# A change to a kernel

A Trainium2 kernel in Tile for eight cores. Each change is traced through the code before it is run; then its result is given, and at the end why.

## The inputs

From the reference program:

~~~python
D_MODEL = 1024
BATCH = 1
SEQ = 1024
DEPTH = 2
N_MIXERS = 2
N_S5_LAYERS = (DEPTH + 1) // 2
N_ATTN_LAYERS = DEPTH // 2
N_META = 16
GRID_W = 64
HEAD_DIM = 64
N_Q_HEADS = D_MODEL // HEAD_DIM
N_KV_HEADS = N_Q_HEADS // 4
Q_PER_KV = N_Q_HEADS // N_KV_HEADS
QKV_WIDTH = (N_Q_HEADS + 2 * N_KV_HEADS) * HEAD_DIM
QUERY_BLOCK = 128
ROPE_THETA = 10000.0
ROPE_AXIS_DIM = HEAD_DIM // 2
QK_EPS = 1e-6
S5_GROUP_CH = 16
S5_GROUPS = D_MODEL // S5_GROUP_CH
S5_STATE = 64
S5_DT_MIN = 1e-3
S5_DT_MAX = 1e-1
D_FF = -(-8 * D_MODEL // (3 * 256)) * 256
LN_EPS = 1e-5
DEEPNORM_ALPHA = (2.0 * DEPTH) ** 0.25
DEEPNORM_BETA = (8.0 * DEPTH) ** -0.25
kernel_name = "hybrid_s5_gqa_deepnorm_encoder"
~~~

The reference program's inputs, by name, type and shape, before any split over the cores:

~~~text
x: bfloat16 [1, 1024, 1024]
meta_tokens: bfloat16 [16, 1024]
s5_lambda_re: bfloat16 [1, 2, 64, 64]
s5_lambda_im: bfloat16 [1, 2, 64, 64]
s5_log_dt: bfloat16 [1, 2, 64]
s5_b_re: bfloat16 [1, 2, 64, 64, 16]
s5_b_im: bfloat16 [1, 2, 64, 64, 16]
s5_c_re: bfloat16 [1, 2, 64, 16, 64]
s5_c_im: bfloat16 [1, 2, 64, 16, 64]
s5_d: bfloat16 [1, 1024]
s5_w_glu: bfloat16 [1, 1024, 1024]
s5_w_out: bfloat16 [1, 1024, 1024]
attn_w_qkv: bfloat16 [1, 1024, 1536]
attn_q_gain: bfloat16 [1, 64]
attn_k_gain: bfloat16 [1, 64]
attn_w_out: bfloat16 [1, 1024, 1024]
ffn_w_gate: bfloat16 [2, 1024, 2816]
ffn_w_up: bfloat16 [2, 1024, 2816]
ffn_w_down: bfloat16 [2, 2816, 1024]
ln_gain: bfloat16 [2, 2, 1024]
ln_bias: bfloat16 [2, 2, 1024]
~~~

## The kernel

This version passes the check below. Parts that the changes do not touch are left out, as marked.

~~~python
import contextlib
import math
import numpy as np
import concourse.bass as bass
import concourse.tile as tile
from concourse import mybir
from concourse.libnrt import PhysicalAddress, get_dma_mask_from_physical, logical_to_physical_core_id
F32 = mybir.dt.float32
I32 = mybir.dt.int32
BF = mybir.dt.bfloat16
FP = mybir.dt.float16
AF = mybir.ActivationFunctionType
ALU = mybir.AluOpType
AX = mybir.AxisListType
ENG = mybir.EngineType
LNEXP = "natural_log_exp_and_others"
ALL8 = ("core_a", "core_b", "hbm")
GROUPS = [list(range(8))]
D = 1024
NT = 130
ALPHA = float((2.0 * 2) ** 0.25)
MAGIC = 12582912.0
TWO_PI = 6.283185
LN_EPS = 1e-5
QK_EPS = 1e-6
NCH = 130
def input_shard_spec():
    return {
        "s5_lambda_re": (None, None, ALL8, None),
        "s5_lambda_im": (None, None, ALL8, None),
        "s5_log_dt": (None, None, ALL8),
        "s5_b_re": (None, None, ALL8, None, None),
        "s5_b_im": (None, None, ALL8, None, None),
        "s5_c_re": (None, None, ALL8, None, None),
        "s5_c_im": (None, None, ALL8, None, None),
        "s5_d": (None, ALL8),
    }
def _rope_table():
    rows = np.repeat(np.arange(16), 64).astype(np.float32)
    cols = np.tile(np.arange(64), 16).astype(np.float32)
    inv = (10000.0 ** (-np.arange(0, 32, 2, dtype=np.float32) / np.float32(32))).astype(np.float32)
    ar, ac = rows[:, None] * inv[None], cols[:, None] * inv[None]
    cos = np.concatenate([np.cos(ar), np.cos(ar), np.cos(ac), np.cos(ac)], 1)
    sin = np.concatenate([-np.sin(ar), np.sin(ar), -np.sin(ac), np.sin(ac)], 1)
    return np.concatenate([cos, sin], 1).astype(np.float32)
def _const_table():
    fwd_b, bwd_b = 7 - np.arange(8), np.arange(8)
    fwd_c, bwd_c = np.arange(9), 8 - np.arange(9)
    kk = np.stack([np.concatenate([fwd_b, fwd_c]), np.concatenate([bwd_b, bwd_c])])
    kk = np.repeat(kk[:, None, :], 4, 1).reshape(-1)
    row = np.concatenate([kk, np.arange(NCH)]).astype(np.float32)
    return np.concatenate([np.eye(128, dtype=np.float32), np.tile(row[None], (128, 1))], 1)
class K:
    pass
def kernel(tc, ins, outs):
    nc = tc.nc
    S = K()
    S.tc, S.nc, S.ins = tc, nc, ins
    consts = nc.inline_tensor(_const_table(), name="consts_tab")
    rope = nc.inline_tensor(_rope_table(), name="rope_tab")
    with (
        tc.sbuf_pool(name="wp", bufs=18) as wp,
        tc.sbuf_pool(name="cp", bufs=1) as cp,
        tc.manual_schedule(engines={ENG.Pool, ENG.Activation, ENG.DVE, ENG.PE, ENG.SP}),
        contextlib.ExitStack() as stack,
    ):
        S.wp, S.cp = wp, cp
        S.npp = 0
        def open_ps():
            S.npp += 1
            S.pst = contextlib.ExitStack()
            S.pp = S.pst.enter_context(tc.psum_pool(name="pp%d" % S.npp, bufs=8))
        def close_ps():
            S.pst.close()
        def ps(shape, dt=F32):
            return S.pp.tile(shape, dt, tag="ps", name="ps")
        def warm(n, p=None):
            p = ps([128, 512]) if p is None else p
            for _ in range(n):
                nc.tensor.matmul(p[:, 0:512], S.ones[:], S.wrm[:], start=True, stop=True, skip_group_check=True)
        S.ps, S.open_ps, S.close_ps, S.warm = ps, open_ps, close_ps, warm
        open_ps()
        stack.callback(close_ps)
        cst = cp.tile([128, 128 + 8 * 17 + NCH], F32, name="cst")
        s5 = K()
        s5.lam = cp.tile([8, 3, 128], BF, name="lam")
        s5.ldt = cp.tile([8, 2], BF, name="ldt")
# ... lines 88 to 94 left out
        xrow = cp.tile([128, D], BF, name="xrow")
        nc.sync.dma_start(out=xrow[:], in_=ins["x"][0, bass.ds(pid * 128, 128), :])
        mrow = cp.tile([2, D], BF, name="mrow")
        nc.sync.dma_start(out=mrow[:], in_=ins["meta_tokens"][bass.ds(pid * 2, 2), :])
        csr = cp.tile([128, 128], F32, name="csr")
        nc.sync.dma_start(out=csr[:], in_=rope[bass.ds(pid * 128, 128), :])
        lnr = cp.tile([64, 128], BF, name="lnr")
        nc.sync.dma_start(out=lnr[0:32, :], in_=ins["ln_gain"][:, :, :].rearrange("i j (n p) -> (i j n) p", p=128))
        nc.sync.dma_start(out=lnr[32:64, :], in_=ins["ln_bias"][:, :, :].rearrange("i j (n p) -> (i j n) p", p=128))
        qkg = cp.tile([128, 2, 64], BF, name="qkg")
        nc.sync.dma_start(out=qkg[:, 0, :], in_=ins["attn_q_gain"][0, :].partition_broadcast(128))
        nc.sync.dma_start(out=qkg[:, 1, :], in_=ins["attn_k_gain"][0, :].partition_broadcast(128))
        S.idf = cst[:, 0:128]
        idb = cp.tile([128, 128], BF, name="idb")
        idh = cp.tile([128, 128], FP, name="idh")
        def make_ident():
            nc.vector.tensor_copy(idb[:], S.idf)
            nc.vector.tensor_copy(idh[:], S.idf)
        S.make_ident = make_ident
        ones = cp.tile([128, 128], BF, name="ones")
        nc.gpsimd.memset(ones[:], 1.0 / D)
        S.wrm = cp.tile([128, 512], BF, name="wrm")
        nc.gpsimd.memset(S.wrm[:].bitcast(I32), 0)
        cb = cp.tile([128, 4], F32, name="cb")
# ... lines 119 to 121 left out
        nc.gpsimd.memset(cb[:, 3:4], LN_EPS / (ALPHA * ALPHA))
        S.cb, S.idb, S.idh, S.ones, S.cst = cb, idb, idh, ones, cst
        W = weight_stream(S)
        w_glu = [W.cols(ins["s5_w_glu"][0], 256 * i, 256) for i in range(4)]
        w_so = [W.cols(ins["s5_w_out"][0], 256 * i, 256) for i in range(4)]
        wg0, wu0 = [], []
        def gate_up0(a, b):
            for i in range(a, b):
                wg0.append(W.cols(ins["ffn_w_gate"][0], 256 * i, 256))
                wu0.append(W.cols(ins["ffn_w_up"][0], 256 * i, 256))
        gate_up0(0, 4)
        gT = s5_mixer(S, s5)
        gate = cp.tile([128, 8], BF, name="gate0")
        nc.sync.dma_start(out=gate[:], in_=gT[:, 0, 0:8])
        gate_up0(4, 11)
        S.lnp = cp.tile([128, 64], F32, name="lnp")
# ... lines 138 to 140 left out
        xT = cp.tile([128, 8, NT], F32, name="xT")
# ... lines 142 to 151 left out
        st3 = cp.tile([128, 2, 6], F32, name="st3")
        gp3 = stack.enter_context(tc.sbuf_pool(name="gp3", bufs=1))
        g3 = gp3.tile([128, 2, D], BF, name="g3")
        x3 = gp3.tile([128, D], FP, name="x3")
        h3f = gp3.tile([128, 8, 128], FP, name="h3f")
        with (
            tc.sbuf_pool(name="fmp", bufs=1) as fm,
            tc.sbuf_pool(name="atp", bufs=1) as ap,
        ):
            S.cp = fm
            def at(shape, dt, name, bufs=1):
                return ap.tile(shape, dt, name=name, tag=name, bufs=bufs)
            att = attn_setup(S, csr, qkg, at)
            S.warm(4)
            z = fm.tile([128, 8, NT], BF, name="z")
            for b in range(3):
# ... lines 168 to 172 left out
                th = fm.tile([128, 3, NT], FP, name="th", bufs=2)
# ... lines 174 to 176 left out
            def evict1(r, p, sl):
                nc.vector.scalar_tensor_tensor(r, p, 0.5, xT[:, sl], ALU.mult, ALU.add)
# ... lines 179 to 182 left out
            nc.scalar.preload_act_table_set(LNEXP)
            for i, (nm, l) in enumerate((("ln_gain", 1), ("ln_bias", 1))):
                nc.sync.dma_start(out=g3[:, i, :], in_=ins[nm][1, l, :].partition_broadcast(128))
            w_kv = [W.part(ins["attn_w_qkv"][0], 512 * i, 4, 1024, 512) for i in range(2)]
            w_q = [[W.part(ins["attn_w_qkv"][0], 512 * i, 4, 512 * j, 512) for i in range(2)] for j in range(2)]
            def evict2(r, p, sl):
                nc.vector.scalar_tensor_tensor(r, h1[:, sl], ALPHA, p, ALU.mult, ALU.add)
            h2 = proj_ln(S, lambda n, k: wd0[k // 2][:, k % 2, n * 128:(n + 1) * 128], hid, 22, evict2, 1)
            wg1, wu1, w_ao = [], [], []
            def later_weights():
                w_ao.extend(W.rows(ins["attn_w_out"][0], 256 * i, 2) for i in range(4))
                for i in range(11):
                    wg1.append(W.cols(ins["ffn_w_gate"][1], 256 * i, 256))
                    wu1.append(W.cols(ins["ffn_w_up"][1], 256 * i, 256))
            attention(S, att, at, x3, h3f, st3, h2, w_kv, w_q, w_ao, later_weights)
            wd1 = [W.rows(ins["ffn_w_down"][1], 256 * i, 2) for i in range(11)]
        with tc.sbuf_pool(name="fin", bufs=1) as fn:
            S.cp = fn
            oall = fn.tile([128, 4, 8, 256], BF, name="oall")
# ... lines 202 to 205 left out
            st4 = fn.tile([128, 2, 6], F32, name="st4")
            r4 = []
            for hf in range(2):
                p = ps([128, 512])
                for n in range(4):
                    nc.tensor.matmul(p[:, n * 128:(n + 1) * 128], h3f[:, hf * 4 + n, :], idh[:], start=(n == 0), stop=False, skip_group_check=True)
                for k in range(22):
                    nc.tensor.matmul(p[:], hid1[:, k, :], wd1[k // 2][:, k % 2, hf * 512:(hf + 1) * 512], start=False, stop=(k == 21), skip_group_check=True)
                nc.vector.bn_stats(st4[:, hf, :], p[:])
                r4.append(p)
            mv, nmr, rs = ln_scale(S, st4, 3)
            xo = fn.tile([128, D], FP, name="xo")
            ob = fn.tile([128, 4, 256], BF, name="ob")
# ... lines 219 to 223 left out
            with tc.collective(replica_groups=GROUPS, shared_outs=[oall[:]], sems=4) as cc:
                for arm in tc.SwitchCoreId([ENG.Pool], n=512):
                    rank = arm.logical % 8
                    to = logical_to_physical_core_id(arm.logical - rank, arm.node_id_4, trn_type="TRN2")
                    pa = PhysicalAddress.from_phys(to, node_id=arm.node_id_4)
                    mask = get_dma_mask_from_physical(arm.pa.phys, to)
                    for q in range(4):
                        cc.remote_dma(oall[:, q, rank], ob[:, q], remote_sem=cc.sems[q], pid=pa.pnc, routing_id=pa.rid, dma_engine_mask=mask)
                    if rank == 0:
                        total = sum(
# ... lines 234 to 240 left out
def weight_stream(S):
    nc, wp = S.nc, S.wp
    class Stream:
        def new(self):
            return wp.tile([128, 2048], BF, tag="w", name="w")
        def cols(self, w, c0, n):
            t = self.new()[:].rearrange("p (k c) -> p k c", k=8)
            nc.sync.dma_start(out=t, in_=w[:, c0:c0 + n].rearrange("(k p) c -> p k c", p=128))
            return t
        def rows(self, w, r0, nk):
            t = self.new()[:].rearrange("p (k c) -> p k c", k=nk)
            nc.sync.dma_start(out=t, in_=w[r0:r0 + 128 * nk, :].rearrange("(k p) c -> p k c", p=128))
            return t
        def part(self, w, r0, nk, c0, n):
            t = self.new()[:].rearrange("p (k c) -> p k c", k=nk)
            nc.sync.dma_start(out=t, in_=w[r0:r0 + 128 * nk, c0:c0 + n].rearrange("(k p) c -> p k c", p=128))
            return t
    return Stream()
def load_s5(S, s, pid):
    nc, ins, cp = S.nc, S.ins, S.cp
    s.xc = cp.tile([128, 8, 128], BF, name="xc")
    nc.sync.dma_start(out=s.xc[:], in_=ins["x"][0, :, bass.ds(pid * 128, 128)].rearrange("(j t) c -> j t c", t=8))
    s.xm = cp.tile([2, 8, 128], BF, name="xm")
    nc.sync.dma_start(out=s.xm[:], in_=ins["meta_tokens"][:, bass.ds(pid * 128, 128)].rearrange("(j t) c -> j t c", t=8))
    s.b = cp.tile([128, 2, 8, 16], BF, name="bload")
    for i, nm in enumerate(("s5_b_re", "s5_b_im")):
        nc.scalar.dma_start(out=s.b[:, i, :, :], in_=ins[nm][0].rearrange("d (gp g2) n c -> (g2 n) (d gp) c", g2=2))
    s.c = cp.tile([128, 2, 2, 2, 64], BF, name="cload")
    for i, nm in enumerate(("s5_c_re", "s5_c_im")):
        for dup in range(2):
            nc.sync.dma_start(out=s.c[:, i, :, dup, :], in_=ins[nm][0].rearrange("d g c n -> (g c) d n"))
    s.d = cp.tile([8, 16], BF, name="dload")
    nc.scalar.dma_start(out=s.d[:], in_=ins["s5_d"][0].rearrange("(g c) -> g c", c=16))
    return s
def s5_mixer(S, s):
    nc, tc, cp, ps = S.nc, S.tc, S.cp, S.ps
    V, A, G, T = nc.vector, nc.scalar, nc.gpsimd, nc.tensor
    gT = cp.tile([128, 8, NT], BF, name="gT")
    gs = cp.tile([128, 8, NT], BF, name="gs")
    with tc.sbuf_pool(name="s5p", bufs=1) as sp:
        def t(shape, dt, name, tag=None, bufs=1):
            return sp.tile(shape, dt, name=name, tag=tag or name, bufs=bufs)
# ... lines 283 to 300 left out
        lr, li, dt = (t([128, 8], F32, n) for n in ("lr", "li", "dt"))
        A.activation(dt[:], p[:, 2, :], AF.Exp)
        V.tensor_copy(lr[:], p[:, 0, :])
        V.tensor_copy(li[:], p[:, 1, :])
# ... lines 305 to 309 left out
        def bc(a, n):
            return a.unsqueeze(2).to_broadcast([128, 8, n])
        ke = t([128, 8, 17], F32, "ke")
        tt(ke[:], bc(ea[:], 17), kk, ALU.mult)
        mag = t([128, 8, 17], F32, "mag")
        m8 = t([128, 8], F32, "m8")
        A.activation(m8[:], ea[:], AF.Exp, scale=8.0)
        A.activation(mag[:], ke[:], AF.Exp)
        A.preload_act_table_set("trig_and_small")
        ts(r1[:], f1[:], MAGIC, MAGIC, ALU.add, ALU.subtract)
        tt(f1[:], f1[:], r1[:], ALU.subtract)
        def frac_steps(base, mult, shape, name):
            ang, rr = (t(shape, F32, name + x) for x in "ab")
            yield ang, rr
            eng = G if name == "jt" else V
            eng.tensor_tensor(ang[:], base, mult, ALU.mult)
            ts(rr[:], ang[:], MAGIC, MAGIC, ALU.add, ALU.subtract)
            yield
            eng.tensor_tensor(ang[:], ang[:], rr[:], ALU.subtract)
            ts(rr[:].bitcast(I32), ang[:].bitcast(I32), 0x7FFFFFFF, None, ALU.bitwise_and)
            yield
        fs = frac_steps(bc(f1[:], 17), kk, [128, 8, 17], "pt")
        pf, pa = next(fs)
        next(fs)
        next(fs)
        psn, pcs = t([128, 8, 17], F32, "psn"), t([128, 8, 17], F32, "pcs")
        A.activation(psn[:], pf[:], AF.Sin, scale=TWO_PI)
        A.activation(pcs[:], pa[:], AF.Sin, scale=-TWO_PI, bias=S.cb[:, 0:1])
        f8, r8 = t([128, 8], F32, "f8"), t([128, 8], F32, "r8")
        ts(f8[:], f1[:], 8.0, None, ALU.mult)
# ... lines 340 to 349 left out
        xmg = t([2, 8, 16, 8], BF, "xmg")
        A.copy(xmg[:], s.xm[:].rearrange("j s (g c) -> j g c s", c=16))
        bx = t([128, 2, 8, 16, 8], BF, "bx")
        for i in range(2):
# ... lines 354 to 390 left out
        dcol = t([128, 8], F32, "dcol")
        A.copy(dcol[:], p[:])
        dd = t([128, 8, 128], BF, "dd")
        for q in range(2):
            p = ps([128, 4, NCH], BF)
            for i in range(4):
                g = q * 4 + i
                T.transpose(p[:, i, 0:2], xmg[:, g].rearrange("j c s -> j (c s)"), S.idb[0:2, 0:2])
                T.transpose(p[:, i, 2:NCH], xg[:, g].rearrange("j c s -> j (c s)"), S.idb[:])
            A.copy(u[:, q * 4:q * 4 + 4, :], p[:])
        csb = t([128, 2, 8, 16], BF, "csb")
        for i in range(2):
# ... lines 403 to 409 left out
        for i, src in enumerate((prb, pib)):
            A.copy(prx[:, i], src[:].rearrange("p q k -> p (q k)").unsqueeze(2).to_broadcast([128, 72, 16]))
        m8t = t([128, 8, NCH], F32, "m8t")
        A.copy(m8t[:, :, 1:NCH], bc(m8[:], NCH - 1))
        def bq(a, n):
            return a.unsqueeze(2).to_broadcast([128, 8, 16, n])
        bw = t([128, 2, 8, 16, 8], BF, "bw")
        xs = [t([128, 8, 16, 8], BF, "bwx%d" % i, "bwx%d" % (i % 2)) for i in range(4)]
        ys = [t([128, 8, 9, 16], BF, "cwx%d" % i) for i in range(4)]
        def cmul(eng, o, i, j):
            eng.tensor_tensor(ys[o][:], prx[:, i].rearrange("p (q k) c -> p q k c", k=9), csb[:, j].unsqueeze(2).to_broadcast([128, 8, 9, 16]), ALU.mult)
        wt = t([128, 2, 8, 128], BF, "wt")
        wps = []
        def wtr(c):
            p = ps([128, 8, 128], BF)
            for q in range(8):
                T.transpose(p[:, q, :], bw[:, c, q].rearrange("p a b -> p (a b)"), S.idb[:])
            wps.append(p)
# ... lines 428 to 437 left out
        A.activation(tsn[:], jf[:], AF.Sin, scale=TWO_PI)
        A.copy(wt[:, 0], wps[0][:])
        A.activation(tcs[:], ja[:], AF.Sin, scale=-TWO_PI, bias=S.cb[:, 0:1])
        G.memset(m8t[:, :, 0:1], 0.0)
# ... lines 442 to 455 left out
        for d in range(2):
            vs = []
            for c in range(2):
                v = t([128, 4, NCH], BF, "v", "v", 4)
                for gq in range(2):
                    p = ps([128, 2, NCH])
                    for i in range(2):
                        gp = gq * 2 + i
                        for g2 in range(2):
                            g = gp * 2 + g2
                            rhs = u[:, g, :] if d == 0 else u[:, g, ::-1]
                            T.matmul(p[g2 * 64:g2 * 64 + 64, i, :], wt[:, c, d * 4 + gp, g2 * 64:g2 * 64 + 64], rhs, start=True, stop=True, skip_group_check=True)
                    A.copy(v[:, gq * 2:gq * 2 + 2, :], p[:])
                vs.append(v)
            vall.append(vs)
# ... lines 471 to 476 left out
        for d in range(2):
            vs = vall[d]
            sl = slice(d * 4, d * 4 + 4)
            for c in range(2):
# ... lines 481 to 487 left out
                tt(w[:, c, sl], x[:], y[:], ALU.subtract if c else ALU.add)
                if d == 0 and c == 0:
                    for g2 in range(2):
                        hs = slice(g2 * 64, g2 * 64 + 64)
                        tt(cw[hs, 1, :, :, g2, :], ys[2][hs], ys[3][hs], ALU.subtract)
                V.tensor_tensor_scan(ws[:, c, sl].rearrange("p q j -> p (q j)"), m8t[:, sl].rearrange("p q j -> p (q j)"), w[:, c, sl].rearrange("p q j -> p (q j)"), 0.0, ALU.mult, ALU.add)
            for i, (c, tab) in enumerate(((0, tcs), (1, tns), (1, tcs), (0, tsn))):
                o = pst[i]
                dst = o[:, 0:4, 2:132] if d == 0 else o[:, 4:8, 130:0:-1]
                (G if i == 3 or (d == 0 and i == 2) else V).tensor_tensor(dst, ws[:, c, sl], tab[:, sl], ALU.mult)
        for g in range(8):
            A.activation(dd[:, g], S.idb[:], AF.Copy, scale=dcol[:, g:g + 1])
        pq = [ps([128, 4, 8, 16]) for _ in range(2)]
        for c in range(2):
            for gp in range(4):
                for sidx in range(8):
                    for d in range(2):
                        for g2 in range(2):
# ... lines 506 to 510 left out
                            else:
                                rhs, o = cw[hs, c, q, 8 - sidx:9, g2, :], pq[g2][:, gp, 0:sidx + 1, :]
                            T.matmul(o, lhsT, rhs, start=(gp == 0 and sidx == 0 and c == 0 and d == 0), stop=False, skip_group_check=True)
        for gp in range(4):
            for g2 in range(2):
                T.matmul(pq[g2][:, gp].rearrange("p t c -> p c t"), S.idb[:], dd[:, gp * 2 + g2], start=False, stop=(gp == 3), skip_group_check=True)
        for g2 in range(2):
            A.copy(tp[:, :, g2, :, g2, :], pq[g2][:])
        gtok = gs[:, :, 0:128].rearrange("p s (j t) -> p t s j", t=8)
        gmet = gs[:, :, 128:NT].rearrange("p (j h) m -> p h j m", j=2)
        py = [ps([128, 2, NCH]) for _ in range(4)]
        yg = [t([128, 2, NCH], BF, "yg%d" % gp) for gp in range(4)]
        def yscan(gp, d):
            for k4 in range(4):
                for tg in range(2):
                    q = d * 4 + gp
                    k0 = tg * 4 + 1 - d
                    lhsT = cw[:, k4 // 2, q, k0:k0 + 4].rearrange("p k g c -> p (k g c)")
                    rhs = pst[k4][:, q, 1:131] if d == 0 else pst[k4][:, q, 2:132]
                    T.matmul(py[gp][:, tg, :], lhsT, rhs, start=(d == 0 and k4 == 0 and tg == 0), stop=(d == 1 and k4 == 3), skip_group_check=True)
        for gp in range(4):
            yscan(gp, 0)
        for gp in range(4):
            for g2 in range(2):
                for tg in range(2):
                    T.matmul(py[gp][:, tg, :], tp[:, gp, g2, tg * 4:tg * 4 + 4].rearrange("p k g c -> p (k g c)"), u[:, gp * 2 + g2, :], start=False, stop=False, skip_group_check=True)
        for gp in range(4):
            yscan(gp, 1)
            A.activation(yg[gp][:], py[gp][:], AF.Gelu)
            hs = slice(gp * 32, gp * 32 + 32)
            for i in range(4):
                src = yg[gp][i * 32:i * 32 + 32]
                (V.tensor_copy if i < 3 else A.copy)(gtok[hs, i::4], src[:, :, 2:NCH].rearrange("p a (s j) -> p a s j", s=8))
                G.tensor_copy(gmet[hs, i // 2::2, :, i % 2], src[:, :, 0:2])
        with tc.collective(replica_groups=GROUPS, shared_outs=[gT[:]], sems=1) as cc:
            (ra,) = cc.sems
            i1 = cc.remote_dma_broadcast_einops(gT[:], gs[:], remote_sem=ra, rearrange="R p S f -> S p R f")
            cc.wait_inc(ra, i1, acquire=[gT[:]])
    return gT
def proj_ln(S, wsel, src, nk, evict, idx):
    nc, cp, ps = S.nc, S.cp, S.ps
    V, A, T = nc.vector, nc.scalar, nc.tensor
    r = cp.tile([128, 8, NT], FP, name="rr", tag="rr", bufs=1)
    rq = cp.tile([128, 8, NT], BF, name="rq", tag="rq", bufs=1)
    st = ps([128, 2, NT])
    pieces = ((0, 3), (3, 6), (6, 7), (7, 8))
    def stats(a, b):
        for n in range(a, b):
            T.matmul(st[:, 0], S.ones[:], r[:, n], start=(n == 0), stop=(n == 7), skip_group_check=True)
            T.matmul(st[:, 1], S.ones[:], rq[:, n], start=False, stop=(n == 7), skip_group_check=True)
    for j, (a, b) in enumerate(pieces):
        p = ps([128, 3, NT])
# ... lines 563 to 569 left out
    stats(*pieces[-1])
    S.warm(9)
    msq = cp.tile([128, NT], F32, name="msq", tag="msq", bufs=1)
    var = cp.tile([128, NT], F32, name="var", tag="var", bufs=1)
    rs = cp.tile([128, NT], FP, name="rsd", tag="rsd", bufs=1)
    x = cp.tile([128, 8, NT], FP, name="xn", tag="xn", bufs=1)
    h = cp.tile([128, 8, NT], FP, name="hf", tag="hf", bufs=2)
    mean = cp.tile([128, NT], FP, name="mean", tag="mean", bufs=1)
    A.activation(msq[:], st[:, 0], AF.Square)
    A.copy(mean[:], st[:, 0])
    V.tensor_tensor(var[:], st[:, 1], msq[:], ALU.subtract)
    A.activation(var[:], var[:], AF.Ln, bias=S.cb[:, 1:2])
    A.activation(rs[:], var[:], AF.Exp, scale=-0.5)
    for c in range(2):
        V.tensor_tensor(x[:, c * 4:c * 4 + 4], r[:, c * 4:c * 4 + 4], mean[:].unsqueeze(1).to_broadcast([128, 4, NT]), ALU.subtract)
    for c in range(2):
        V.tensor_tensor(x[:, c * 4:c * 4 + 4], x[:, c * 4:c * 4 + 4], rs[:].unsqueeze(1).to_broadcast([128, 4, NT]), ALU.mult)
        for k in range(c * 4, c * 4 + 4):
            g, bb = S.lnp[:, idx * 8 + k:idx * 8 + k + 1], S.lnp[:, 32 + idx * 8 + k:33 + idx * 8 + k]
            if k in (3, 6, 7):
                A.activation(h[:, k], x[:, k], AF.Identity, scale=g, bias=bb)
            else:
                V.tensor_scalar(h[:, k], x[:, k], g, bb, ALU.mult, ALU.add)
    return h
def ln_scale(S, st, eps):
    nc, cp = S.nc, S.cp
    V, A = nc.vector, nc.scalar
    mv = cp.tile([128, 2], F32, name="bmv", tag="bmv", bufs=2)
    V.bn_aggr(mv[:], st[:].rearrange("p a b -> p (a b)"))
    rs = cp.tile([128, 1], F32, name="brs", tag="brs", bufs=2)
    A.activation(rs[:], mv[:, 1:2], AF.Ln, bias=S.cb[:, eps:eps + 1])
    A.activation(rs[:], rs[:], AF.Exp, scale=-0.5)
    nmr = cp.tile([128, 1], F32, name="bnm", tag="bnm", bufs=2)
    V.scalar_tensor_tensor(nmr[:], mv[:, 0:1], -1.0, rs[:], ALU.mult, ALU.mult)
    return mv, nmr, rs
def ffn_up(S, hf, wg, wu, n, sc=None):
    nc, cp, ps = S.nc, S.cp, S.ps
    per = 512 // n
    hid = cp.tile([128, 22, n], BF, name="hid", tag="hid", bufs=1)
    for f0 in range(0, 22, per):
        fs = list(range(f0, min(22, f0 + per)))
        pg, pu = ps([128, per, n]), ps([128, per, n])
        for p, w in ((pg, wg), (pu, wu)):
            for i, f in enumerate(fs):
                for k in range(8):
                    nc.tensor.matmul(p[:, i, :], w[f // 2][:, k, (f % 2) * 128:(f % 2) * 128 + 128], hf[:, k, :], start=(k == 0), stop=(k == 7))
        sg = cp.tile([128, per, n], FP, name="sg", tag="sg", bufs=2)
        nc.scalar.activation(sg[:, 0:len(fs)], pg[:, 0:len(fs)], AF.Silu)
        o, i0, i1 = hid[:, f0:f0 + len(fs)], pu[:, 0:len(fs)], sg[:, 0:len(fs)]
        if sc is None:
            nc.vector.tensor_tensor(o, i0, i1, ALU.mult)
        else:
            nc.vector.scalar_tensor_tensor(o, i0, sc, i1, ALU.mult, ALU.mult)
    return hid
def rms_rope(S, t, p, np_, nh, ct, st, out, tag):
    nc = S.nc
    V, A = nc.vector, nc.scalar
    pv = p.rearrange("p (h d) -> p h d", d=64)
    sq = t([128, nh, 64], FP, "sq" + tag)
    ss = t([128, nh], F32, "ss" + tag)
    xn = t([128, nh, 64], FP, "xn" + tag)
    a = t([128, nh, 64], FP, "ra" + tag)
    b = t([128, nh, 64], FP, "rb" + tag)
    def s1():
        A.activation(sq[0:np_], pv, AF.Square, scale=0.125)
    def s2():
        V.tensor_reduce(ss[0:np_], sq[0:np_], AX.X, ALU.add)
    def s3():
        A.activation(ss[0:np_], ss[0:np_], AF.Ln, bias=S.cb[0:np_, 2:3])
        A.activation(ss[0:np_], ss[0:np_], AF.Exp, scale=-0.5)
    def s4():
        s4a()
        s4b(V)
    def s4a():
        V.tensor_tensor(xn[0:np_], pv, ss[0:np_].unsqueeze(2).to_broadcast([np_, nh, 64]), ALU.mult)
    def s4b(e):
        if st is None:
            e.tensor_tensor(out, xn[0:np_], ct, ALU.mult)
            return
        e.tensor_tensor(a[:], xn[:], ct, ALU.mult)
        xv = xn[:].rearrange("p h (a b c) -> p (h a) b c", a=2, b=2)
        e.tensor_tensor(b[:].rearrange("p h (a b c) -> p (h a) b c", a=2, b=2), xv[:, :, ::-1, :], st.rearrange("p h (a b c) -> p (h a) b c", a=2, b=2), ALU.mult)
        e.tensor_tensor(out, a[:], b[:], ALU.add)
    return s1, s2, s3, s4, s4a, s4b
def attn_setup(S, csr, qkg, t):
    nc = S.nc
    V, G = nc.vector, nc.gpsimd
    a = K()
    base = t([128, 2, 2, 64], F32, "ropeb")
    for i, sc in ((0, 0.125), (1, 1.0)):
        g = qkg[:, i, :]
        V.scalar_tensor_tensor(base[:, i, 0, :], csr[:, 0:64], sc, g, ALU.mult, ALU.mult)
        gv = g.rearrange("p (a b c) -> p a b c", a=2, b=2)
        sv = csr[:, 64:128].rearrange("p (a b c) -> p a b c", a=2, b=2)
        ov = base[:, i, 1, :].rearrange("p (a b c) -> p a b c", a=2, b=2)
        for b in range(2):
            V.scalar_tensor_tensor(ov[:, :, b], sv[:, :, b], sc, gv[:, :, 1 - b], ALU.mult, ALU.mult)
    a.ctq, a.stq = t([128, 16, 64], FP, "ctq"), t([128, 16, 64], FP, "stq")
    a.ctk, a.stk = t([128, 4, 64], FP, "ctk"), t([128, 4, 64], FP, "stk")
    for o, i, j, nh in ((a.ctk, 1, 0, 4), (a.stk, 1, 1, 4), (a.ctq, 0, 0, 16), (a.stq, 0, 1, 16)):
        G.tensor_copy(o[:], base[:, i, j, :].unsqueeze(1).to_broadcast([128, nh, 64]))
    a.kg4 = t([2, 4, 64], FP, "kg4")
    G.tensor_copy(a.kg4[:], qkg[0:2, 1, :].unsqueeze(1).to_broadcast([2, 4, 64]))
    a.mall = t([64, 8, 16], FP, "mall")
    a.kall = t([128, 8, 512], FP, "kall")
    a.vall = t([128, 8, 260], FP, "vall")
    a.kmt = t([128, 4, 128], FP, "kmt")
    a.vloc = t([128, 4, 65], FP, "vloc")
    a.vmt = t([128, 4, 65], FP, "vmt")
    a.qt = t([128, 16, 128], FP, "qt")
    G.memset(a.kall[64:128], 0.0)
    G.memset(a.kall[64:65], 1.0)
    G.memset(a.kmt[:], 0.0)
    G.memset(a.kmt[64:65, :, 0:16], 1.0)
    G.memset(a.vmt[:], 0.0)
    G.memset(a.vloc[:, :, 64:65], 1.0)
    G.memset(a.vmt[0:16, :, 64:65], 1.0)
    G.memset(a.qt[64:128], 0.0)
    return a
def attention(S, a, t, x3, h3f, st3, h2, w_kv, w_q, w_ao, later_weights):
    nc, tc, ps = S.nc, S.tc, S.ps
    V, A, G, T = nc.vector, nc.scalar, nc.gpsimd, nc.tensor
    kall, vall, kmt, vmt, qt = a.kall, a.vall, a.kmt, a.vmt, a.qt
    S.close_ps()
    stack = contextlib.ExitStack()
    pa = stack.enter_context(tc.psum_pool(name="pa", bufs=2))
    pk = pa.tile([128, 512], F32, tag="p1", name="pk")
    pqt = [pa.tile([128, 2, 512], F32, tag="p2", name="pq") for _ in range(2)]
    pqs = [pqt[j][:, 0] for j in range(2)]
    pmt = pa.tile([2, 512], F32, tag="ms", name="pm")
    pm = pmt[:]
    def qmm(j):
        for k in range(8):
            T.matmul(pqs[j], h2[:, k, 0:128], w_q[j][k // 4][:, k % 4, :], start=(k == 0), stop=(k == 7))
    kr = t([128, 4, 64], FP, "kr")
    qr = t([128, 16, 64], FP, "qr")
    kmr = t([2, 4, 64], FP, "kmr")
    rk = rms_rope(S, t, pk[:, 0:256], 128, 4, a.ctk[:], a.stk[:], kr[:], "k")
    rq = [rms_rope(S, t, pqs[j], 128, 8, a.ctq[:, j * 8:j * 8 + 8], a.stq[:, j * 8:j * 8 + 8], qr[:, j * 8:j * 8 + 8], "q%d" % j) for j in range(2)]
    rm = rms_rope(S, t, pm[:, 0:256], 2, 4, a.kg4[:], None, kmr[:], "m")
    kloc = t([64, 512], FP, "kloc")
    for k in range(8):
        T.matmul(pk[:], h2[:, k, 0:128], w_kv[k // 4][:, k % 4, :], start=(k == 0), stop=(k == 7))
    vmr = t([2, 4, 64], FP, "vmr")
    mloc = t([64, 16], FP, "mloc")
    mall = a.mall
    def qtr(j, p):
        for h in range(8):
            T.transpose(p[:, h, :], qr[:, j * 8 + h, :], S.idh[:])
        A.copy(qt[0:64, j * 8:j * 8 + 4], p[:, 0:4])
        A.copy(qt[0:64, j * 8 + 4:j * 8 + 8], p[:, 4:8])
    qmm(0)
    rk[0]()
    rk[1]()
    rk[2]()
    rk[3]()
    A.copy(a.vloc[:, :, 0:64], pk[:, 256:512].rearrange("p (h d) -> p h d", d=64))
    rq[0][0]()
    p = pa.tile([64, 4, 128], FP, tag="p1", name="pkt")
    for h in range(4):
        T.transpose(p[:, h, :], kr[:, h, :], S.idh[:])
    A.copy(kloc[:], p[:].rearrange("p h t -> p (h t)"))
    for k in range(8):
        T.matmul(pm, h2[:, k, 128:NT], w_kv[k // 4][:, k % 4, :], start=(k == 0), stop=(k == 7))
    rq[0][1]()
    rq[0][2]()
    rm[0]()
    A.copy(vmr[:].rearrange("p h d -> p (h d)"), pm[:, 256:512])
    qmm(1)
    rq[0][3]()
    rm[1]()
    rm[2]()
    rq[1][0]()
    qtr(0, pa.tile([64, 8, 128], FP, tag="ms", name="pq0t"))
    rm[3]()
    rq[1][1]()
    rq[1][2]()
    p = pa.tile([64, 2, 4, 2], FP, tag="ms", name="pmt")
    for h in range(4):
        T.transpose(p[:, 0, h, :], kmr[:, h, :], S.idh[0:2, 0:2])
        T.transpose(p[:, 1, h, :], vmr[:, h, :], S.idh[0:2, 0:2])
    A.copy(mloc[:], p[:].rearrange("p a h j -> p (a h j)"))
    rq[1][4]()
    with tc.collective(replica_groups=GROUPS, shared_outs=[kall[0:64], mall[:], vall[:]], sems=3) as cc:
        ra, rb, rc = cc.sems
        i1 = cc.remote_dma_broadcast_einops(kall[0:64], kloc[:], remote_sem=ra, repeat="R p f -> S p R f")
        i3 = cc.remote_dma_broadcast_einops(vall[:], a.vloc[:].rearrange("p h d -> p (h d)"), remote_sem=rc, repeat="R p f -> S p R f")
        i2 = cc.remote_dma_broadcast_einops(mall[:], mloc[:], remote_sem=rb, repeat="R p f -> S p R f")
        cc.wait_inc(ra, i1, acquire=[kall[0:64]])
        cc.wait_inc(rb, i2, acquire=[mall[:]])
        cc.wait_inc(rc, i3, acquire=[vall[:]])
    gate = t([128, 8], FP, "gate")
    nc.sync.dma_start(out=gate[0:64], in_=mall[:, 0, 0:8])
    later_weights()
    mx = t([128, 16, 3], F32, "mx")
    osb = t([128, 16, 64], FP, "osb")
    nm = t([128, 16], FP, "nm")
    ot = t([128, 8, 128], FP, "ot")
    with stack:
        pts, avs = {}, {}
        def p1(h):
            for hf in range(2):
                p = pa.tile([128, 4, 128], F32, tag="p1", name="p1")
                T.matmul(p[:], qt[:, h, :], kall[:, hf * 4:hf * 4 + 4, (h // 4) * 128:(h // 4) * 128 + 128], start=True, stop=True)
                V.tensor_reduce(mx[:, h, hf:hf + 1], p[:].rearrange("p a b -> p (a b)"), AX.X, ALU.max)
        def negmax(g):
            pn = pa.tile([128, 512], F32, tag="ms", name="pnm")
            pm4 = pn[:, 0:64].rearrange("p (a b) -> p a b", a=4)
            for i in range(4):
                T.matmul(pm4[:, i, :], qt[:, g * 4 + i, :], kmt[:, g, 0:16], start=(i == 0), stop=(i == 3), skip_group_check=True)
            V.tensor_reduce(mx[:, g * 4:g * 4 + 4, 2], pm4, AX.X, ALU.max)
            V.tensor_reduce(nm[:, g * 4:g * 4 + 4], mx[:, g * 4:g * 4 + 4], AX.X, ALU.max, negate=True)
            for i in range(4):
                T.matmul(pn[64:65, i * 128:(i + 1) * 128], nm[:, g * 4 + i:g * 4 + i + 1], S.idh[:], start=(i == 0), stop=(i == 3), skip_group_check=True)
            A.copy(qt[64:65, g * 4:g * 4 + 4].rearrange("p a q -> p (a q)"), pn[64:65, :])
        def p2(g, i):
            rhs = qt[:, g * 4:g * 4 + 4].rearrange("p a q -> p (a q)")
            if i == 0:
                pts[g] = t([128, 9, 512], FP, "pt", bufs=2)
            pt = pts[g]
            p = pa.tile([128, 2, 512], F32, tag="p2", name="p2")
            if i < 4:
                for j in range(2):
                    T.matmul(p[:, j], kall[:, 2 * i + j, g * 128:(g + 1) * 128], rhs, start=True, stop=True)
                A.activation(pt[:, 2 * i:2 * i + 2], p[:], AF.Exp)
            else:
                T.matmul(p[:, 0], kmt[:, g, :], rhs, start=True, stop=True)
                A.activation(pt[:, 8], p[:, 0], AF.Exp)
        def av(g, i):
            if i == 0:
                avs[g] = pa.tile([128, 4, 65], F32, tag="ms", name="pav")
            p, pt = avs[g], pts[g]
            for r in range(9):
                v = vall[:, r, g * 65:(g + 1) * 65] if r < 8 else vmt[:, g, :]
                T.matmul(p[:, i, :], pt[:, r, i * 128:(i + 1) * 128], v, start=(r == 0), stop=(r == 8))
        def norm(g):
            p = avs[g]
            rc = t([128, 4], F32, "rc", bufs=2)
            V.reciprocal(rc[:], p[:, :, 64])
            V.scalar_tensor_tensor(osb[:, g * 4:g * 4 + 4], p[:, :, 0:64], 1.0 / ALPHA, rc[:].unsqueeze(2).to_broadcast([128, 4, 64]), ALU.mult, ALU.mult)
        def otr(g):
            p = pa.tile([128, 2, 128], FP, tag="ms", name="pot")
            for j in range(2):
                i = g * 2 + j
                T.transpose(p[:, j, :], osb[:, 2 * i:2 * i + 2].rearrange("p a d -> p (a d)"), S.idh[:])
            V.tensor_copy(ot[:, 2 * g:2 * g + 2], p[:])
        pw = pa.tile([128, 2, 512], F32, tag="p2", name="pw")
        S.warm(4, pw[:, 0])
        p1(0)
        S.warm(2, pw[:, 0])
        p1(1)
        S.warm(2, pw[:, 0])
        rq[1][5](G)
        vmT = t([64, 4, 8, 2], FP, "vmT")
        mv = mall[:].rearrange("p r (x h j) -> p x h r j", x=2, h=4)
        G.tensor_copy(kmt[0:64, :, 0:16].rearrange("p h (r j) -> p h r j", j=2), mv[:, 0])
        G.tensor_copy(vmT[:], mv[:, 1])
        p1(2)
        S.warm(2, pw[:, 0])
        p1(3)
        S.warm(4, pw[:, 0])
        negmax(0)
        S.warm(2, pw[:, 0])
        po = []
        def outp(hf, ks):
            for k in ks:
                T.matmul(po[hf][:], ot[:, k, :], w_ao[k // 2][:, k % 2, hf * 512:(hf + 1) * 512], start=False, stop=(k == 7), skip_group_check=True)
        def resid(hf):
            po.append(pa.tile([128, 512], F32, tag="p1", name="po"))
            for n in range(4):
                T.matmul(po[hf][:, n * 128:(n + 1) * 128], h2[:, hf * 4 + n, 0:128], S.idh[:], start=(n == 0), stop=False, skip_group_check=True)
        lead = {(0, 0): (4, 5), (0, 1): (6, 7)}
        for g in range(4):
            for i in range(4):
                p2(g, i)
                for h in lead.get((g, i), (g * 4 + i + 6,)):
                    if h < 16:
                        p1(h)
                if (g, i) == (0, 0):
                    qtr(1, pa.tile([64, 8, 128], FP, tag="ms", name="pq1t"))
                    p = pa.tile([16, 4, 64], FP, tag="ms", name="pvm")
                    for h in range(4):
                        T.transpose(p[:, h, :], vmT[:, h].rearrange("p r j -> p (r j)"), S.idh[0:64, 0:64])
                    A.copy(vmt[0:16, :, 0:64], p[:])
                if g > 0:
                    av(g - 1, i)
                if i == 2 and g < 3:
                    negmax(g + 1)
                if g == 3:
                    if i % 2 == 0:
                        resid(i // 2)
                    outp(i // 2, (0, 1) if i % 2 == 0 else (2, 3))
            p2(g, 4)
            if g > 0:
                norm(g - 1)
                otr(g - 1)
        outp(0, (4, 5))
        outp(1, (4, 5))
        for i in range(4):
            av(3, i)
        norm(3)
        otr(3)
        for hf in range(2):
            outp(hf, (6, 7))
            V.bn_stats(st3[:, hf, :], po[hf][:])
        pw = pa.tile([128, 2, 512], F32, tag="p2", name="pw")
        S.warm(9, pw[:, 0])
        mv, nmr, rs = ln_scale(S, st3, 3)
        V.tensor_scalar(x3[:, 0:512], po[0][:], mv[:, 0:1], rs[:], ALU.subtract, ALU.mult)
        A.activation(x3[:, 512:D], po[1][:], AF.Identity, scale=rs[:], bias=nmr[:])
        for ks in (range(5), range(5, 8)):
            p = pa.tile([128, 5, 128], FP, tag="ms", name="pxt")
            for k in ks:
                T.transpose(p[:, k % 5, :], x3[:, k * 128:(k + 1) * 128], S.idh[:])
            for k in ks:
                g, bb = S.lnp[:, 16 + k:17 + k], S.lnp[:, 48 + k:49 + k]
                if k < 5:
                    V.tensor_scalar(h3f[:, k], p[:, k % 5], g, bb, ALU.mult, ALU.add)
                else:
                    A.activation(h3f[:, k], p[:, k % 5], AF.Identity, scale=g, bias=bb)
            S.warm(3, pw[:, 0])
    S.open_ps()
~~~

## The check

Each version is built for the chip and then run in the instruction-level simulator with its race detector on. The run must end, and the outputs must be finite and agree with the reference within bounds. A version can fail by a data race, a semaphore race, a deadlock, NaN or inf, wrong values, a read of memory that it has not written, or a refusal by the build. The simulator fills memory that was never written with NaN and refuses most reads of bytes that still belong to an earlier tile. Tile gives a tile its slot at its first write; tiles of one tag take their slots in the order in which the code first writes them, while other ready work may be reordered; a deadlock over slots is found when the kernel is built.

## Change 1, to the kernel above

~~~diff
--- before.py
+++ after.py
@@ -772,16 +772,25 @@
                 p = pa.tile([128, 4, 128], F32, tag="p1", name="p1")
                 T.matmul(p[:], qt[:, h, :], kall[:, hf * 4:hf * 4 + 4, (h // 4) * 128:(h // 4) * 128 + 128], start=True, stop=True)
                 V.tensor_reduce(mx[:, h, hf:hf + 1], p[:].rearrange("p a b -> p (a b)"), AX.X, ALU.max)
-        def negmax(g):
+        def negmax_a(h0, n):
             pn = pa.tile([128, 512], F32, tag="ms", name="pnm")
-            pm4 = pn[:, 0:64].rearrange("p (a b) -> p a b", a=4)
-            for i in range(4):
-                T.matmul(pm4[:, i, :], qt[:, g * 4 + i, :], kmt[:, g, 0:16], start=(i == 0), stop=(i == 3), skip_group_check=True)
-            V.tensor_reduce(mx[:, g * 4:g * 4 + 4, 2], pm4, AX.X, ALU.max)
-            V.tensor_reduce(nm[:, g * 4:g * 4 + 4], mx[:, g * 4:g * 4 + 4], AX.X, ALU.max, negate=True)
-            for i in range(4):
-                T.matmul(pn[64:65, i * 128:(i + 1) * 128], nm[:, g * 4 + i:g * 4 + i + 1], S.idh[:], start=(i == 0), stop=(i == 3), skip_group_check=True)
-            A.copy(qt[64:65, g * 4:g * 4 + 4].rearrange("p a q -> p (a q)"), pn[64:65, :])
+            pm4 = pn[:, 0:n * 16].rearrange("p (a b) -> p a b", a=n)
+            for i in range(n):
+                T.matmul(pm4[:, i, :], qt[:, h0 + i, :], kmt[:, h0 // 4, 0:16], start=(i == 0), stop=(i == n - 1), skip_group_check=True)
+            V.tensor_reduce(mx[:, h0:h0 + n, 2], pm4, AX.X, ALU.max)
+            V.tensor_reduce(nm[:, h0:h0 + n], mx[:, h0:h0 + n], AX.X, ALU.max, negate=True)
+            return pn
+        def negmax_b(h0, n, pn):
+            for i in range(n):
+                T.matmul(pn[64:65, i * 128:(i + 1) * 128], nm[:, h0 + i:h0 + i + 1], S.idh[:], start=(i == 0), stop=(i == n - 1), skip_group_check=True)
+            A.copy(qt[64:65, h0:h0 + n].rearrange("p a q -> p (a q)"), pn[64:65, 0:n * 128])
+        def p2h(j, i):
+            if j == 0 and i == 0:
+                pts[0] = t([128, 9, 512], FP, "pt", bufs=2)
+            p = pa.tile([128, 4, 256], F32, tag="p2", name="p2h")
+            for r in range(4):
+                T.matmul(p[:, r], kall[:, 4 * i + r, 0:128], qt[:, 2 * j:2 * j + 2].rearrange("p a q -> p (a q)"), start=(r % 2 == 0), stop=(r % 2 == 1), skip_group_check=True)
+            A.activation(pts[0][:, 4 * i:4 * i + 4, j * 256:(j + 1) * 256], p[:], AF.Exp)
         def p2(g, i):
             rhs = qt[:, g * 4:g * 4 + 4].rearrange("p a q -> p (a q)")
             if i == 0:
@@ -807,8 +816,8 @@
             rc = t([128, 4], F32, "rc", bufs=2)
             V.reciprocal(rc[:], p[:, :, 64])
             V.scalar_tensor_tensor(osb[:, g * 4:g * 4 + 4], p[:, :, 0:64], 1.0 / ALPHA, rc[:].unsqueeze(2).to_broadcast([128, 4, 64]), ALU.mult, ALU.mult)
-        def otr(g):
-            p = pa.tile([128, 2, 128], FP, tag="ms", name="pot")
+        def otr(g, tag="ms"):
+            p = pa.tile([128, 2, 128], FP, tag=tag, name="pot")
             for j in range(2):
                 i = g * 2 + j
                 T.transpose(p[:, j, :], osb[:, 2 * i:2 * i + 2].rearrange("p a d -> p (a d)"), S.idh[:])
@@ -824,12 +833,13 @@
         mv = mall[:].rearrange("p r (x h j) -> p x h r j", x=2, h=4)
         G.tensor_copy(kmt[0:64, :, 0:16].rearrange("p h (r j) -> p h r j", j=2), mv[:, 0])
         G.tensor_copy(vmT[:], mv[:, 1])
+        S.warm(2, pw[:, 0])
+        pn = negmax_a(0, 2)
         p1(2)
         S.warm(2, pw[:, 0])
+        negmax_b(0, 2, pn)
         p1(3)
-        S.warm(4, pw[:, 0])
-        negmax(0)
-        S.warm(2, pw[:, 0])
+        qtr(1, pa.tile([64, 8, 128], FP, tag="ms", name="pq1t"))
         po = []
         def outp(hf, ks):
             for k in ks:
@@ -838,31 +848,44 @@
             po.append(pa.tile([128, 512], F32, tag="p1", name="po"))
             for n in range(4):
                 T.matmul(po[hf][:, n * 128:(n + 1) * 128], h2[:, hf * 4 + n, 0:128], S.idh[:], start=(n == 0), stop=False, skip_group_check=True)
-        lead = {(0, 0): (4, 5), (0, 1): (6, 7)}
-        for g in range(4):
+        p2h(0, 0)
+        pn = negmax_a(2, 2)
+        p1(4)
+        p2h(0, 1)
+        negmax_b(2, 2, pn)
+        p1(5)
+        p2h(1, 0)
+        p = pa.tile([16, 4, 64], FP, tag="ms", name="pvm")
+        for h in range(4):
+            T.transpose(p[:, h, :], vmT[:, h].rearrange("p r j -> p (r j)"), S.idh[0:64, 0:64])
+        A.copy(vmt[0:16, :, 0:64], p[:])
+        p1(6)
+        p2h(1, 1)
+        p1(7)
+        p2(0, 4)
+        pn = negmax_a(4, 4)
+        p1(8)
+        negmax_b(4, 4, pn)
+        p1(9)
+        for g in range(1, 4):
             for i in range(4):
                 p2(g, i)
-                for h in lead.get((g, i), (g * 4 + i + 6,)):
-                    if h < 16:
-                        p1(h)
-                if (g, i) == (0, 0):
-                    qtr(1, pa.tile([64, 8, 128], FP, tag="ms", name="pq1t"))
-                    p = pa.tile([16, 4, 64], FP, tag="ms", name="pvm")
-                    for h in range(4):
-                        T.transpose(p[:, h, :], vmT[:, h].rearrange("p r j -> p (r j)"), S.idh[0:64, 0:64])
-                    A.copy(vmt[0:16, :, 0:64], p[:])
-                if g > 0:
-                    av(g - 1, i)
                 if i == 2 and g < 3:
-                    negmax(g + 1)
+                    pn = negmax_a(g * 4 + 4, 4)
+                if i == 3 and g < 3:
+                    negmax_b(g * 4 + 4, 4, pn)
+                if g * 4 + i + 6 < 16:
+                    p1(g * 4 + i + 6)
+                if i == 0 and g > 1:
+                    otr(g - 2, "p1")
+                av(g - 1, i)
                 if g == 3:
                     if i % 2 == 0:
                         resid(i // 2)
                     outp(i // 2, (0, 1) if i % 2 == 0 else (2, 3))
             p2(g, 4)
-            if g > 0:
-                norm(g - 1)
-                otr(g - 1)
+            norm(g - 1)
+        otr(2)
         outp(0, (4, 5))
         outp(1, (4, 5))
         for i in range(4):
~~~

### Trace

1. The diff, hunk by hunk.
 - `negmax` splits into `negmax_a(h0, n)` (tag `ms`; writes `mx[..., 2]` and `nm`, returns `pn`) and `negmax_b(h0, n, pn)` (partition 64 of `pn`, then `qt[64:65]`).
 - New `p2h(j, i)`: tag `p2`, shape [128, 4, 256] F32; creates `pts[0]` and writes column half `j` of it.
 - `otr` takes a tag, `ms` or `p1`.
 - Lead-in: one added warm pair, `negmax_a(0, 2)` before `p1(2)`, `negmax_b` after it, `qtr(1)` moved up, two old warm calls and `negmax(0)` removed.
 - Group 0 is unrolled by hand with `p2h`, `negmax` on (2,2) and (4,4), `pvm`, `p1(4..9)` and `p2(0,4)`.
 - The loop runs g = 1..3; `otr(0)` and `otr(1)` go to `p1`, one group later; `otr(2)` comes after the loop.

2. Heads covered by `p1`. Lead-in: 0, 1, 2, 3. Unrolled part: 4, 5, 6, 7, 8, 9. Loop: `if g * 4 + i + 6 < 16` gives 10, 11, 12, 13 at g=1, then 14, 15 at g=2, and none at g=3. All sixteen appear once.

3. Does any `negmax_a` read `mx` too early? (0,2) follows `p1(0)` and `p1(1)`. (2,2) follows `p1(3)`. (4,4) follows `p1(7)`. (8,4) is at g=1, i=2, after `p1(11)` at i=1. (12,4) is at g=2, i=2, after `p1(15)` at i=1. Each reads columns 0 and 1 from `p1` and column 2 from its own reduce, so `mx[:, h0:h0 + n]` is fully written.

4. Could `p1` see a row 64 that already holds a negated maximum? `kall[64:65]` is 1.0, so a filled row would shift the scores. `negmax_b(0,2)` writes heads 0 and 1 after their `p1`; the following `p1(3)` reads head 3. `negmax_b(4,4)` writes 4..7, followed by `p1(9)`. At g=1, i=3 `negmax_b(8,4)` writes 8..11, then `p1(13)` runs. No head is written before its own `p1`, and `negmax_a` also reads row 64 as zero from `G.memset(a.qt[64:128], 0.0)`.

5. Operands of `negmax_a(0, 2)`. `pm4` is `pn[:, 0:32]` as [128, 2, 16]; the matmul takes `qt[:, 0 + i, :]` and `kmt[:, 0, 0:16]`. `kmt` is filled by the `G.tensor_copy` written just above, with the memset rows 64.. already present. For h0=2, `h0 // 4` is still 0; for 4, 8, 12 it is 1, 2, 3. The reduce writes [128, 2] from [128, 2, 16]. Legal shapes, VectorE with one PSUM input.

6. `negmax_b` reuses the bank. `pn[64:65, i * 128:...]` with `start=(i == 0)` clears bits in the quadrant 64..95 of that bank, and the next piece finds clear bits and overwrites, which is the first_mm behaviour the Trainium skill gives under PSUM. Does it overwrite `pm4` before VectorE has read it? Its stationary operand is `nm`, produced by a VectorE reduce that consumes the `mx` column written from `pm4`. That data dependency puts the matmul after the read. The copy takes `pn[64:65, 0:n * 128]`: 256 columns for n=2, both pieces written.

7. `p2h` accumulation flags. The tile is 4 × 256 × 4 = 4096 bytes, two banks, equal to the other `p2` tiles. r=0 writes columns 0..255 of the first bank with start; r=1 writes 256..511 without start, onto bits just cleared and not set by r=0, so it overwrites. r=2 and r=3 repeat this in the second bank. Each matmul has 256 output columns within one bank. Nothing is summed wrongly across r.

8. `p2h` indexing. j=0, i=0 covers ranks 0..3, i=1 ranks 4..7, with `kall[:, 4 * i + r, 0:128]` for group 0. Output goes to `pts[0][:, 4 * i:4 * i + 4, j * 256:(j + 1) * 256]`; heads 2j and 2j+1 occupy exactly those columns in the old layout. `p2(0, 4)` fills rank slot 8 for all four heads, and since i is 4 it does not replace `pts[0]`. So every byte that `av(0, i)` reads, r = 0..8 and i = 0..3, has a writer.

9. Are heads 2 and 3 shifted before `p2h(1, 0)`? Order: `negmax_a(2, 2)`, `p1(4)`, `p2h(0, 1)`, `negmax_b(2, 2, pn)`, `p1(5)`, `p2h(1, 0)`. The copy to `qt[64:65, 2:4]` precedes the read in the code, and Tile orders it. Likewise `p2h(0, 0)` follows `negmax_b(0, 2)`. `p2(1, 0)` follows `negmax_b(4, 4)`.

10. Slots of `ms`, two of them. Sequence: `pm`, `pq0t`, `pmt`, pn(0,2), `pq1t`, pn(2,2), `pvm`, pn(4,4), pav0, pn(8,4), pav1, pn(12,4), pav2, pot2, pav3, pot3, then `pxt`. A wait on something later in the code could be a cycle.
 - pn(0,2) takes the slot of `pq0t`, whose copies are done earlier in the code; `pq1t` takes that of `pmt`.
 - pn(2,2) needs pn(0,2) finished: `negmax_b(0, 2, pn)` stands before it.
 - `pvm` needs `pq1t` copied: earlier. pn(4,4) needs pn(2,2) copied: earlier. pav0 needs `pvm` copied: earlier.
 - At g=1, i=2, pn(8,4) needs pn(4,4), finished before the loop. pav0 and pn(8,4) are both live until i=3; no third `ms` is first written between.
 - At g=2, i=0, pav1 takes the slot of pav0 or of pn(8,4); `norm(0)` and `negmax_b` both stand earlier. At i=2 pn(12,4) finds the other free.
 - After the loop pot2 needs pn(12,4), pav3 needs pav2 past `norm(2)`, pot3 needs pot2 copied. All point backwards.

11. Slots of `p1`. `otr(0, "p1")` comes after `p1(14)`, before `p1(15)`; `otr(1, "p1")` at g=3, i=0 before `resid(0)`. Each `pot` ends with `V.tensor_copy(ot[...], p[:])`. `resid(1)` at i=2 needs the slot of `otr(1)`, freed by a copy earlier in the code. After both `po` tiles hold the slots, nothing else asks for `p1`: `otr(2)` and `otr(3)` use the default `ms`. No cycle.

12. Slots of `p2`. `pw` takes `pqt[0]`; its last use is the warm after `p1(2)`. `p2h(0, 0)` takes `pqt[1]`, last read by `rq[1][4]()`, earlier. `p2h(0, 1)` takes `pw`, no later use of that tile remains, since `pw` is rebound before the final warms. Tag `pt` with two buffers: `pts[2]` at g=2 waits for `av(0, 3)` at g=1, i=3, earlier.

13. `qtr(1)` moved before `p2h(0, 0)`. It reads `qr[:, 8:16]`, written by `rq[1][5](G)` above it. Heads 8..15 are first read by `p1(8)`, later. The reads of heads 0..7 are disjoint from its copies.

14. `otr` against `outp`. `norm(0)` ends g=1 and `otr(0)` is at g=2; `norm(1)` ends g=2 and `otr(1)` is at g=3, i=0. `outp(0, (0, 1))` needs `otr(0)`, `outp(0, (2, 3))` at i=1 needs `otr(1)`, `outp(., (4, 5))` follows `otr(2)`, and (6, 7) follows `otr(3)`. All present. `vmt[0:16]` is filled by the `pvm` copy before `av(0, 0)`.

15. Bank conflicts: new two-engine traffic on one bank includes `pn` (closed in step 6) and `p2h`, whose `Exp` read Tile orders after the matmuls. The left-out lines of `proj_ln` are untouched by the diff.

16. Weighing: no fault survives. The riskiest new access is `p2h`'s second matmul without start into a bank shared with r=0; it closes on `start=(r % 2 == 0)` with disjoint columns. Next is `pn` held across `p1`, closed by the slot order of step 10. The forecast is a pass.

Verdict before the run: it passes the check (chance of passing: 92 in 100).

### Result

The version passed the check.

## Why change 1 passed

A near version read memory that it had not written, or went out of bounds:

~~~text
concourse.bass_interp.WorkerFailure: Worker process crashed during simulation: 1 (exit code 1), 2 (exit code 1), 3 (exit code 1), 4 (exit code 1), 5 (exit code 1), 6 (exit code 1), 7 (exit code 1), 8 (exit code 1)
Worker 1 raised RuntimeError: Attempt to read data for sbuf tensor mx_2063 (id: 252) accessed memory that's potentially conflicting with
- cwx1_351 (line 282, id: 96)
(The other workers' errors are in this exception's `raised`, and on stderr.)
~~~

From that version to this one:

~~~diff
--- before.py
+++ after.py
@@ -867,4 +867,5 @@
         p1(8)
         negmax_b(4, 4, pn)
+        p1(9)
         for g in range(1, 4):
             for i in range(4):
@@ -874,6 +875,6 @@
                 if i == 3 and g < 3:
                     negmax_b(g * 4 + 4, 4, pn)
-                if g * 4 + i + 5 < 16:
-                    p1(g * 4 + i + 5)
+                if g * 4 + i + 6 < 16:
+                    p1(g * 4 + i + 6)
                 if i == 0 and g > 1:
                     otr(g - 2, "p1")
~~~

The easiest place to break is the second reduce in `negmax_a`, which reads all three columns of `mx[:, h0:h0 + n]`. The first reduce writes only column 2; columns 0 and 1 come from `p1(h)`. Every `p1` of the heads `h0:h0 + n` must therefore stand before the `negmax_a` that reads them.

In the loop `negmax_a` comes before the `p1` call of the same trip. With `g * 4 + i + 6`, the trip g=1, i=1 runs `p1(11)` and `negmax_a(8, 4)` follows at i=2. At g=2, i=1 it is `p1(15)`, before `negmax_a(12, 4)`. The extra `p1(9)` before the loop keeps the sequence complete.

The near version lacked that call and used `+ 5`. There i=1 reached only `p1(10)`, and `p1(11)` came after `negmax_a(8, 4)` in the same trip. Columns 0 and 1 of head 11 had no earlier writer, so those bytes still belonged to `cwx1`. The message names the read of `mx` and the tile `cwx1` but no instruction; the reader is this reduce, since `mx` is local to `attention`, which is printed whole, and no other instruction there reads it.

The deciding rule comes from the check's statement and the message: most reads of bytes that still belong to an earlier tile are refused, and this reduce's read was. Tile orders a read after writes that precede it in the code, and a later `p1` is no such write.

On a chip. No chip run of this version is shown, and a pass in the simulator leaves that open.

The trace in hindsight. The forecast was right. Step 3 decided it: it set each `negmax_a` against the last `p1` it needs, including `p1(11)` at i=1 before (8,4) at i=2 and `p1(15)` at i=1 before (12,4). Step 2 supplied the head coverage. A recount of the heads, slot sequences, bank sizes and shapes agrees with the code. No step rests on a left-out line. The build settles that the slots of steps 10 to 12 do not deadlock, and the run settles, for the simulator, the flags of steps 6 and 7; the near run confirms that the margin in step 3 is a single `p1` call.

To carry over. When a software-pipelined loop is shifted by a step, compare, trip by trip and in code order, the last producer of each index with the first reader that takes the whole group, because one call too late leaves part of the tile unwritten.
